# A change to a kernel

A Trainium2 kernel in Tile for eight cores. Each change is traced through the code before it is run; then its result is given, and at the end why.

## The reference

~~~python
import jax, jax.numpy as jnp
from jax import lax
import numpy as np
D_MODEL = 1024
BATCH = 1
SEQ = 1024
DEPTH = 1
D_MIX = D_MODEL
D_A = D_MIX // 2
D_B = D_MIX - D_A
N_HEADS_A = 4
HEAD_DIM_A = D_A // N_HEADS_A
CHUNK = 128
N_GROUPS_B = 4
GROUP_DIM_B = D_B // N_GROUPS_B
D_IN = 3 * D_A + 2 * D_B
EPS = 1e-6
kernel_name = "hybrid_gmlp_fnet_encoder_layer"
def rms_norm(x, g):
    xf = x.astype(jnp.float32)
    ms = jnp.mean(xf * xf, axis=-1, keepdims=True)
    return (xf * lax.rsqrt(ms + EPS)).astype(x.dtype) * g
def layer_norm(x, g, b):
    xf = x.astype(jnp.float32)
    mu = jnp.mean(xf, axis=-1, keepdims=True)
    var = jnp.mean(jnp.square(xf - mu), axis=-1, keepdims=True)
    return ((xf - mu) * lax.rsqrt(var + EPS)).astype(x.dtype) * g + b
def spatial_gating(u, v, w_s, b_s, ln_g, ln_b):
    bsz, s, _ = u.shape
    v = layer_norm(v, ln_g, ln_b)
    vc = v.reshape(bsz, s // CHUNK, CHUNK, N_HEADS_A, HEAD_DIM_A)
    mixed = jnp.einsum('hpq,bcqhd->bcphd', w_s, vc) + b_s.T[None, None, :, :, None]
    return u * mixed.reshape(bsz, s, D_A)
def fourier_mix(z, w_f, b_f):
    bsz, s, _ = z.shape
    zg = z.reshape(bsz, s, N_GROUPS_B, GROUP_DIM_B).astype(jnp.float32)
    f = jnp.fft.fftn(zg, axes=(1, 3), norm="ortho").real.astype(z.dtype)
    y = jnp.einsum('bsgc,gce->bsge', f, w_f) + b_f
    return y.reshape(bsz, s, D_B)
def setup_float32(seed: int = 0) -> dict:
    key = jax.random.key(0)
    ks = jax.random.split(key, 16)
    f32 = jnp.float32
    x = jax.random.normal(ks[0], (BATCH, SEQ, D_MODEL), f32)
    pre_g = 1.0 + 0.02 * jax.random.normal(ks[1], (DEPTH, D_MODEL), f32)
    post_g = 1.0 + 0.02 * jax.random.normal(ks[2], (DEPTH, D_MODEL), f32)
    w_in = jax.random.normal(ks[3], (DEPTH, D_MODEL, D_IN), f32) * D_MODEL ** -0.5
    ln_g = 1.0 + 0.02 * jax.random.normal(ks[4], (DEPTH, D_A), f32)
    ln_b = 0.02 * jax.random.normal(ks[5], (DEPTH, D_A), f32)
    w_s = jax.random.normal(ks[6], (DEPTH, N_HEADS_A, CHUNK, CHUNK), f32) * CHUNK ** -0.5
    b_s = 0.02 * jax.random.normal(ks[7], (DEPTH, N_HEADS_A, CHUNK), f32)
    w_f = jax.random.normal(ks[8], (DEPTH, N_GROUPS_B, GROUP_DIM_B, GROUP_DIM_B), f32) * GROUP_DIM_B ** -0.5
    b_f = 0.02 * jax.random.normal(ks[9], (DEPTH, N_GROUPS_B, GROUP_DIM_B), f32)
    w_out = jax.random.normal(ks[10], (DEPTH, D_MIX, D_MODEL), f32) * D_MIX ** -0.5
    return {"x": x, "pre_g": pre_g, "post_g": post_g, "w_in": w_in,
            "ln_g": ln_g, "ln_b": ln_b, "w_s": w_s, "b_s": b_s,
            "w_f": w_f, "b_f": b_f, "w_out": w_out}
def reference_float32(x, pre_g, post_g, w_in, ln_g, ln_b, w_s, b_s, w_f, b_f, w_out):
    for l in range(DEPTH):
        h = rms_norm(x, pre_g[l])
        p = jnp.einsum('bsd,de->bse', h, w_in[l])
        u_a, v_a, g_a, z_b, g_b = jnp.split(
            p, [D_A, 2 * D_A, 3 * D_A, 3 * D_A + D_B], axis=-1)
        a = spatial_gating(jax.nn.gelu(u_a, approximate=False),
                           jax.nn.gelu(v_a, approximate=False),
                           w_s[l], b_s[l], ln_g[l], ln_b[l]) * jax.nn.silu(g_a)
        b = fourier_mix(z_b, w_f[l], b_f[l]) * jax.nn.silu(g_b)
        y = jnp.einsum('bse,ed->bsd', jnp.concatenate([a, b], axis=-1), w_out[l])
        x = x + rms_norm(y, post_g[l])
    return x
_first_inputs = setup_float32
def setup_float32(seed=0):
    import zlib
    import numpy as np
    out = dict(_first_inputs(seed))
    spreads = {}
    factors = {}
    for name, (base, spread) in spreads.items():
        noise = np.random.default_rng([zlib.crc32(name.encode()), seed]).standard_normal(out[name].shape)
        drawn = base * np.exp(spread * noise) if base else spread * noise
        out[name] = __import__('jax').numpy.asarray(drawn.astype(out[name].dtype))
    for name, factor in factors.items():
        out[name] = (out[name] * factor).astype(out[name].dtype)
    return out
_narrow_inputs = setup_float32
def setup_float32(seed=0):
    out = dict(_narrow_inputs(seed))
    wider = {'post_g': 4.42, 'ln_g': 7.21, 'ln_b': 6.11, 'b_s': 6.78, 'b_f': 4.28}
    for name, times in wider.items():
        mean = out[name].mean()
        out[name] = (mean + times * (out[name] - mean)).astype(out[name].dtype)
    return out
_drawn_inputs = setup_float32
def setup_float32(seed=0):
    import zlib
    import numpy as np
    out = dict(_drawn_inputs(seed))
    spreads = {}
    factors = {}
    for name, (base, spread) in spreads.items():
        noise = np.random.default_rng([zlib.crc32(name.encode()), seed]).standard_normal(out[name].shape)
        drawn = base * np.exp(spread * noise) if base else spread * noise
        out[name] = __import__('jax').numpy.asarray(drawn.astype(out[name].dtype))
    for name, factor in factors.items():
        out[name] = (out[name] * factor).astype(out[name].dtype)
    return out
def setup_inputs():
    return {k: jnp.asarray(v).astype(jnp.bfloat16) for k, v in setup_float32(0).items()}
def reference(**inputs):
    out = reference_float32(**{k: v.astype(jnp.float32) for k, v in inputs.items()})
    return jax.tree.map(lambda v: v.astype(jnp.bfloat16), out)
~~~

## The kernel

This version passes the check below.

~~~python
import numpy as np
import ml_dtypes
import concourse.bass as bass
from concourse import mybir
from concourse.libnrt import PhysicalAddress, get_dma_mask_from_physical, logical_to_physical_core_id
BF = mybir.dt.bfloat16
F32 = mybir.dt.float32
ACT = mybir.ActivationFunctionType
ALU = mybir.AluOpType
ENG = mybir.EngineType
EPS = 1e-6
N = 1024
GROUP = [list(range(8))]
ARMS = 512
def input_shard_spec():
    half = (None, "core_a", None, None)
    return {
        "w_s": half,
        "w_f": half,
        "b_s": (None, "core_a", None),
        "b_f": (None, "core_a", None),
        "ln_g": (None, "core_a"),
        "ln_b": (None, "core_a"),
    }
def _tables():
    n = np.arange(N)
    seq = np.zeros((8, 128, 4, 258))
    low = np.zeros((8, 8, 258))
    for r in range(8):
        k = 128 * r + np.arange(129)
        ang = 2 * np.pi * ((n[:, None] * k[None, :]) % N) / N
        both = np.concatenate([np.cos(ang), np.sin(ang)], axis=1)
        for d in range(4):
            q = r ^ d
            seq[r, 1:, d] = both[q * 128 + 1:q * 128 + 128]
            low[r, d * 2] = (both[q * 128] + both[(7 - q) * 128]) / 2
            low[r, d * 2 + 1] = (both[q * 128] - both[(7 - q) * 128]) / 2
    d = np.arange(128)
    a2 = 2 * np.pi * ((d[:, None] * d[None, :]) % 128) / 128
    k = 1.0 / np.sqrt(N * 128.0)
    chan = np.concatenate([np.cos(a2) * k, -np.sin(a2) * k, np.eye(128)], axis=1)
    bf = ml_dtypes.bfloat16
    return seq.reshape(8 * 128, 4 * 258).astype(bf), low.reshape(64, 258).astype(bf), chan.astype(bf)
PIECES = [
    (0, 2, 3, 1),
    (0, 4, 5, 1),
    (0, 6, 7, 1),
    (0, 1, 4, 2),
    (0, 5, 8, 2),
    (1, 1, 4, 1),
    (1, 4, 7, 2),
    (1, 5, 8, 2),
]
EARLY = (2, 4)
def _core(arm, rank):
    logical = arm.logical - arm.logical % 8 + rank
    phys = logical_to_physical_core_id(logical, arm.node_id_4, trn_type="TRN2")
    pa = PhysicalAddress.from_phys(phys, node_id=arm.node_id_4)
    return pa, get_dma_mask_from_physical(arm.pa.phys, phys)
def kernel(tc, ins, outs):
    nc = tc.nc
    out = outs[0]
    seq_np, low_np, chan_np = _tables()
    seq_d = nc.inline_tensor(seq_np, name="seq_dft")
    low_d = nc.inline_tensor(low_np, name="low_dft")
    chan_d = nc.inline_tensor(chan_np, name="chan_dft")
    x_d = ins["x"][0]
    w_in = ins["w_in"][0]
    w_out = ins["w_out"][0]
    with (
        tc.sbuf_pool(name="sb", bufs=1) as sb,
        tc.psum_pool(name="ps", bufs=1) as ps,
    ):
        def S(shape, dt, name):
            return sb.tile(shape, dt, name=name)
        zall = S([128, 4, 512], BF, "zall")
        stall = S([128, 2, 2, 6], F32, "stall")
        yrecv = S([128, N], BF, "yrecv")
        oall = S([128, 8, N], BF, "oall")
        with (
            tc.collective(
                replica_groups=GROUP,
                shared_outs=[zall[:], stall[:], yrecv[:], oall[:]],
                sems=14,
            ) as cc,
            tc.manual_schedule(engines={ENG.PE, ENG.Activation, ENG.DVE, ENG.SP, ENG.Pool}),
        ):
            _body(tc, ins, out, cc, S, ps, seq_d, low_d, chan_d, x_d, w_in, w_out, zall, stall, yrecv, oall)
def _body(tc, ins, out, cc, S, ps, seq_d, low_d, chan_d, x_d, w_in, w_out, zall, stall, yrecv, oall):
    nc = tc.nc
    z_sem, st_sem, done, y_sems, o_sems = cc.sems[0], cc.sems[1], cc.sems[2], cc.sems[3:6], cc.sems[6:14]
    def send(rank_of, dst, src, sem, split=None, block=False):
        for arm in tc.SwitchCoreId([ENG.Pool], n=ARMS):
            me = arm.logical % 8
            transfers = []
            used = 0
            for t, (target, d) in enumerate(rank_of(me)):
                pa, mask = _core(arm, target)
                if split:
                    mask &= split[t]
                used |= mask
                piece = src(d) if callable(src) else src
                transfers.append(
                    bass.RemoteDMATransfer(
                        dma_engine_mask=mask,
                        srcs=[piece],
                        dsts=[bass.Dst(dst(d), rid=pa.rid, pnc=pa.pnc, write_sem=sem.sem)],
                        alu_op=bass.HOSTGEN_ALU_COPY,
                    )
                )
            cc.remote_dma_fused(transfers, local_sem=done)
            cc.wait_inc(done, bin(used).count("1"), acquire_for_writing=[piece], block_collective=block)
    ident = S([128, 128], BF, "ident")
    chan = S([128, 256], BF, "chan")
    vecs = S([12, 128], BF, "vecs")
    x = S([128, 2, N], BF, "x")
    wz = S([128, 8, 256], BF, "wz")
    wvu = S([128, 8, 2, 256], BF, "wvu")
    wg = S([128, 8, 2, 256], BF, "wg")
    ws = S([128, 2, 128], BF, "ws")
    wf = S([128, 2, 128], BF, "wf")
    lnb = S([1, 256], BF, "lnb")
    bs = S([1, 256], BF, "bs")
    seq = S([128, 4, 258], BF, "seq")
    low = S([128, 258], BF, "low")
    zlow = S([128, 256], BF, "zlow")
    wo = S([128, 4, N], BF, "wo")
    pog = S([128, N], BF, "pog")
    nc.scalar.dma_start(out=ident[:], in_=chan_d[:, 256:384])
    nc.scalar.dma_start(out=ws[:], in_=ins["w_s"][0].rearrange("h p q -> p h q"))
    nc.scalar.dma_start(out=vecs[0:8, :], in_=ins["pre_g"][0].rearrange("(j p) -> j p", p=128))
    nc.scalar.dma_start(out=lnb[:], in_=ins["ln_b"][0:1, :])
    nc.scalar.dma_start(out=bs[:], in_=ins["b_s"].rearrange("l h p -> l (h p)"))
    one = S([128, 128], BF, "one")
    mh = S([128, 2], F32, "mh")
    nc.vector.memset(mh[:], -0.5)
    nc.vector.memset(one[:], 1.0)
    junk = S([128, 2], BF, "junk")
    nc.scalar.activation(junk[:], mh[:], ACT.Gelu)
    sp_pid = nc.sync.partition_id()
    nc.sync.dma_start(out=x[:, 0, :], in_=x_d[bass.ds(896 - sp_pid * 128, 128), :])
    nc.sync.dma_start(out=x[:, 1, :], in_=x_d[bass.ds(sp_pid * 128, 128), :])
    sp_half = nc.sync.snap((sp_pid // 4) * 256)
    w4 = w_in.rearrange("(j p) (t e) -> p j t e", p=128, e=512)
    def load_w(dst, j, t):
        nc.sync.dma_start(out=dst, in_=w4[:, j:j + 4, t, bass.ds(sp_half, 256)])
    for j in (0, 4):
        load_w(wz[:, j:j + 4, :], j, 3)
    for j in (0, 4):
        load_w(wvu[:, j:j + 4, 1, :], j, 1)
        load_w(wvu[:, j:j + 4, 0, :], j, 0)
    for j in (0, 4):
        load_w(wg[:, j:j + 4, 0, :], j, 2)
        if j == 0:
            load_w(wg[:, j:j + 4, 1, :], j, 4)
    def bank(name):
        return ps.tile([128, 512], F32, name=name, tag="proj", bufs=4)
    def trbank(name):
        return ps.tile([128, 8, 128], BF, name=name, tag="tr", bufs=2)
    def ybank(c):
        return ps.tile([128, 512], F32, name="y_ps%d" % c, tag="y", bufs=2)
    sq = S([128, N], BF, "sq")
    ssx = S([128, 2], F32, "ssx")
    rst = S([128, 2], F32, "rst")
    hrst = S([128, 2], F32, "hrst")
    vt = S([128, 12], F32, "vt")
    hT = S([128, 2, 8, 128], BF, "hT")
    mirror = S([128, 128], BF, "mirror")
    zs = S([128, 2, 256], BF, "zs")
    warm = ybank(0)
    for _ in range(28):
        nc.tensor.matmul(warm[:, 0:128], one[:], one[:], start=True, stop=True)
    vt_ps = trbank("vt_ps")
    nc.tensor.transpose(vt_ps[:, 0, 0:8], vecs[0:8, :], ident[0:8, 0:8])
    nc.vector.tensor_copy(vt[:, 0:8], vt_ps[:, 0, 0:8])
    def square(i):
        nc.scalar.activation(sq[:], x[:, i, :], ACT.Square, scale=1.0 / 32, accum_out=ssx[:, i:i + 1])
    def x_half(i, j, tag, act=False):
        xt_ps = ps.tile([128, 8, 128], BF, name="xt_ps", tag=tag, bufs=2)
        for k in range(4):
            nc.tensor.transpose(xt_ps[:, k, :], x[:, i, (j + k) * 128:(j + k + 1) * 128], ident[:])
        if act:
            for k in range(j, j + 4):
                nc.scalar.activation(hT[:, i, k, :], xt_ps[:, k - j, :], ACT.Copy, scale=vt[:, k:k + 1])
        else:
            nc.vector.tensor_tensor(
                hT[:, i, j:j + 4, :], xt_ps[:, 0:4, :], vt[:, j:j + 4].unsqueeze(2).to_broadcast([128, 4, 128]), ALU.mult
            )
    wst = S([128, 2, 128], BF, "wst")
    mc = S([128, 3, 256], BF, "mc")
    rw = S([1, 256], BF, "rw")
    tb = S([128, 256], BF, "tb")
    def const_wst():
        t = ps.tile([128, 8, 128], BF, name="wst_ps", tag="y", bufs=2)
        for h in range(2):
            nc.tensor.transpose(t[:, h, :], ws[:, h, :], ident[:])
        nc.vector.tensor_copy(wst[:], t[:, 0:2, :])
    def const_vt():
        p = trbank("vt2_ps")
        nc.tensor.transpose(p[:, 0, 0:12], vecs[:], ident[0:12, 0:12])
        nc.vector.tensor_copy(vt[:, 8:12], p[:, 0, 8:12])
    def const_m():
        p = ybank(1)
        for i in range(2):
            nc.tensor.matmul(p[:, i * 256:(i + 1) * 256], chan[:, i * 128:(i + 1) * 128], wf[:].rearrange("p g e -> p (g e)"), start=True, stop=True)
        nc.scalar.copy(mc[:, 0:2, :].rearrange("p a b -> p (a b)"), p[:])
        nc.scalar.activation(mc[:, 2, :], p[:, 256:512], ACT.Copy, scale=-1.0)
    def const_rw():
        p = ybank(0)
        nc.tensor.matmul(p[0:1, 0:256], one[:, 0:1], wst[:].rearrange("p h q -> p (h q)"), start=True, stop=True)
        nc.scalar.copy(rw[:], p[0:1, 0:256])
    def const_tb():
        p = ybank(1)
        for h in range(2):
            sl = slice(h * 128, h * 128 + 128)
            nc.tensor.matmul(p[:, sl], lnb[:, sl], rw[:, sl], start=True, stop=False)
            nc.tensor.matmul(p[:, sl], one[0:1, 0:128], bs[:, sl], start=False, stop=True)
        nc.scalar.copy(tb[:], p[:, 0:256])
    z_ps = [bank("z_ps%d" % i) for i in range(2)]
    def z_half(i, j0):
        for j in range(j0, j0 + 4):
            nc.tensor.matmul(z_ps[i][:, 0:256], hT[:, i, j, :], wz[:, j, :], start=(j == 0), stop=(j == 7))
    nc.gpsimd.memset(low[:], 0.0)
    nc.gpsimd.memset(zlow[:], 0.0)
    nc.gpsimd.tensor_copy(mirror[:, 0:1], ident[:, 0:1])
    nc.gpsimd.tensor_copy(mirror[:, 1:128], ident[:, 127:0:-1])
    square(0)
    x_half(0, 0, "tr")
    x_half(0, 4, "tr")
    x_half(1, 4, "y", act=True)
    square(1)
    x_half(1, 0, "tr")
    z_half(0, 0)
    const_wst()
    nc.vector.tensor_scalar(rst[:], ssx[:], EPS, None, ALU.add)
    nc.gpsimd.tensor_tensor(rst[:], rst[:], mh[:], ALU.pow)
    z_half(0, 4)
    z_half(1, 0)
    z_half(1, 4)
    nc.vector.tensor_scalar(hrst[:], rst[:], 0.5, None, ALU.mult)
    for i in range(2):
        nc.scalar.activation(zs[:, i, :], z_ps[i][:, 0:256], ACT.Copy, scale=rst[:, i:i + 1])
    def fold():
        nc.tensor.matmul(z_ps[0][:, 256:512], mirror[:], zs[:, 0, :], start=True, stop=True)
        for t, op in enumerate((ALU.add, ALU.subtract)):
            nc.vector.tensor_tensor(zall[:, 0, t * 256:(t + 1) * 256], zs[:, 1, :], z_ps[0][:, 256:512], op)
        send(
            lambda me: [(me ^ d, d) for d in (1, 2, 3)],
            lambda d: zall[:, d, :],
            zall[:, 0, :],
            z_sem,
            split=[0x1F, 0x3E0, 0x7C00],
        )
        cc.wait_inc(z_sem, 15, acquire=[zall[:, 1:4, :]])
        nc.gpsimd.memset(wg[0:1, 4, 1, 0:1], 0.0)
        load_w(wg[:, 4:8, 1, :], 4, 4)
        nc.sync.dma_start(out=chan[:], in_=chan_d[:, 0:256])
        nc.sync.dma_start(out=wf[:], in_=ins["w_f"][0].rearrange("g c e -> c g e"))
        nc.sync.dma_start(out=vecs[8:10, :], in_=ins["ln_g"][0].rearrange("(j p) -> j p", p=128))
        nc.sync.dma_start(out=vecs[10:12, :], in_=ins["b_f"][0])
        nc.sync.dma_start(out=low[0:8, :], in_=low_d[bass.ds(sp_pid * 8, 8), :])
        nc.sync.dma_start(out=seq[:].rearrange("p j k -> p (j k)"), in_=seq_d[bass.ds(sp_pid * 128, 128), :])
        nc.sync.dma_start(out=zlow[0:8, :], in_=zall[0:1].rearrange("o d (t c) -> o (d t) c", t=2))
    def load_wo(j):
        nc.sync.dma_start(out=wo[:, j:j + 2, :], in_=w_out[bass.ds(sp_half + j * 256, 256), :].rearrange("(j p) e -> p j e", p=128))
    vu = S([128, 2, 512], BF, "vu")
    mv = S([128, 2, 2], F32, "mv")
    vr = S([128, 2], F32, "vr")
    vn = S([128, 2, 256], BF, "vn")
    th = S([128, 2, 512], BF, "th")
    sig = S([128, 2, 512], BF, "sig")
    sg = S([128, 2, 512], BF, "sg")
    us = S([128, 2, 256], BF, "us")
    sgT = S([128, 2, 256], BF, "sgT")
    mx = S([128, 2, 256], BF, "mx")
    aT = S([128, 2, 256], BF, "aT")
    bT = S([128, 2, 256], BF, "bT")
    def proj(banks, w, i, j0):
        for j in range(j0, j0 + 4):
            nc.tensor.matmul(banks[i][:], hT[:, i, j, :], w[:, j].rearrange("p t e -> p (t e)"), start=(j == 0), stop=(j == 7))
    vps = [bank("vu_ps%d" % i) for i in range(2)]
    for e in (256, 0):
        for i in range(2):
            for j in range(4):
                nc.tensor.matmul(vps[i][:, e:e + 256], hT[:, i, j, :], wvu[:, j, e // 256, :], start=(e > 0 and j == 0), stop=False)
            if e == 0 and i == 0:
                fold()
        if e:
            const_rw()
    const_tb()
    for i in range(2):
        proj(vps, wvu, i, 4)
        nc.scalar.activation(vu[:, i, :], vps[i][:], ACT.Gelu, scale=rst[:, i:i + 1])
        nc.vector.bn_stats(stall[:, i, 0, :], vu[:, i, 256:512])
    send(
        lambda me: [(7 - me, 0), (7 - me, 1)],
        lambda i: stall[:, 1 - i, 1, :],
        lambda i: stall[:, i, 0, :],
        st_sem,
        split=[0xFF, 0xFF00],
    )
    cc.wait_inc(st_sem, 8, acquire=[stall[:, :, 1, :]])
    nc.gpsimd.memset(wo[0:1, 0:3:2, 0:1], 0.0)
    load_wo(0)
    load_wo(2)
    nc.sync.dma_start(out=pog[:], in_=ins["post_g"][0:1, :].to_broadcast([128, N]))
    gps = [bank("g_ps0"), None]
    def act_gate(i):
        nc.scalar.activation(th[:, i, :], gps[i][:], ACT.Tanh, scale=hrst[:, i:i + 1])
    proj(gps, wg, 0, 0)
    for t in range(2):
        for j in range(4, 8):
            sl = slice(t * 256, t * 256 + 256)
            nc.tensor.matmul(gps[0][:, sl], hT[:, 0, j, :], wg[:, j, t, :], start=False, stop=(t == 1 and j == 7))
    act_gate(0)
    const_vt()
    const_m()
    def norm_v():
        for k in range(2):
            nc.vector.bn_aggr(mv[:, k, :], stall[:, k].rearrange("p a b -> p (a b)"))
        nc.vector.tensor_scalar(vr[:], mv[:, :, 1], EPS, None, ALU.add)
        nc.gpsimd.tensor_tensor(vr[:], vr[:], mh[:], ALU.pow)
    def scale_v():
        for k in range(2):
            nc.vector.tensor_scalar(vn[:, k, :], vu[:, k, 256:512], mv[:, k, 0:1], vr[:, k:k + 1], ALU.subtract, ALU.mult)
    def gate(i):
        nc.vector.tensor_scalar(sig[:, i, :], th[:, i, :], 1.0, hrst[:, i:i + 1], ALU.add, ALU.mult)
        nc.vector.tensor_tensor(sg[:, i, :], sig[:, i, :], gps[i][:], ALU.mult)
    def gate_u(i):
        nc.vector.tensor_tensor(us[:, i, :], sg[:, i, 0:256], vu[:, i, 0:256], ALU.mult)
    def gate_tr(i, part):
        t = trbank("gt_ps")
        for h in range(2):
            a = us[:, i, h * 128:(h + 1) * 128] if part == 0 else sg[:, i, 256 + h * 128:384 + h * 128]
            nc.tensor.transpose(t[:, h, :], a, ident[:])
        t = t[:, 0:2, :].rearrange("p a b -> p (a b)")
        if part:
            nc.scalar.copy(sgT[:, i, :], t)
        return t
    uv = S([128, 2, 258], BF, "uv")
    def dft(g):
        p = bank("uv_ps")
        for d in range(4):
            for t in range(2):
                sl = slice(t * 129, t * 129 + 129)
                lhs = zall[:, d, t * 256 + g * 128:t * 256 + g * 128 + 128]
                nc.tensor.matmul(p[:, sl], lhs, seq[:, d, sl], start=(d == 0 and t == 0), stop=False)
        nc.tensor.matmul(p[:, 0:258], zlow[:, g * 128:g * 128 + 128], low[:], start=False, stop=True)
        nc.scalar.copy(uv[:, g, :], p[:, 0:258])
    def mix(i, m):
        for h in range(2):
            nc.tensor.matmul(m[:, i * 256 + h * 128:i * 256 + h * 128 + 128], vn[:, i, h * 128:(h + 1) * 128], wst[:, h, :], start=True, stop=True)
    def chan_mix(i, p):
        for g in range(2):
            sl = slice(i * 256 + g * 128, i * 256 + g * 128 + 128)
            ml = slice(g * 128, g * 128 + 128)
            u = uv[:, g, 0:128] if i else uv[:, g, 128:0:-1]
            v = uv[:, g, 129:257] if i else uv[:, g, 257:129:-1]
            nc.tensor.matmul(p[:, sl], mc[:, 0, ml], u, start=True, stop=False)
            nc.tensor.matmul(p[:, sl], mc[:, 1 if i else 2, ml], v, start=False, stop=True)
    def mixed(i, m):
        for h in range(2):
            sl = slice(h * 128, h * 128 + 128)
            nc.vector.scalar_tensor_tensor(mx[:, i, sl], m[:, i * 256 + h * 128:i * 256 + h * 128 + 128], vt[:, 8 + h:9 + h], tb[:, sl], ALU.mult, ALU.add)
    def a_part(i, t):
        nc.vector.tensor_tensor(aT[:, i, :], mx[:, i, :], t, ALU.mult)
    def b_part(i, p):
        for g in range(2):
            sl = slice(g * 128, g * 128 + 128)
            nc.vector.scalar_tensor_tensor(bT[:, i, sl], p[:, i * 256 + g * 128:i * 256 + g * 128 + 128], vt[:, 10 + g:11 + g], sgT[:, i, sl], ALU.add, ALU.mult)
    def y_mm(i, y, sl, j, last):
        l = aT[:, i, j * 128:(j + 1) * 128] if j < 2 else bT[:, i, (j - 2) * 128:(j - 1) * 128]
        nc.tensor.matmul(y[:, 0:sl.stop - sl.start], l, wo[:, j, sl], start=(j == 0), stop=last)
    norm_v()
    gate(0)
    gate_u(0)
    scale_v()
    gps[1] = bank("g_ps1")
    proj(gps, wg, 1, 0)
    dft(0)
    dft(1)
    gate_tr(0, 1)
    t = gate_tr(0, 0)
    m = bank("mix_ps")
    mix(0, m)
    mix(1, m)
    mixed(0, m)
    a_part(0, t)
    mixed(1, m)
    proj(gps, wg, 1, 4)
    halves = [slice(0, 256), slice(256, 512)]
    for sl in halves:
        nc.scalar.activation(th[:, 1, sl], gps[1][:, sl], ACT.Tanh, scale=hrst[:, 1:2])
    for sl in halves:
        nc.scalar.activation(sig[:, 1, sl], th[:, 1, sl], ACT.Identity, scale=hrst[:, 1:2], bias=hrst[:, 1:2])
    p = bank("b_ps")
    chan_mix(0, p)
    chan_mix(1, p)
    b_part(0, p)
    for sl in halves:
        nc.vector.tensor_tensor(sg[:, 1, sl], sig[:, 1, sl], gps[1][:, sl], ALU.mult)
    gate_u(1)
    ysend = S([128, N], BF, "ysend")
    cols = [slice(0, 512), slice(512, 768), slice(768, 1024)]
    y0 = [ybank(0), ybank(1), bank("y_ps2")]
    def y_part(i, y, c):
        for j in range(4):
            y_mm(i, y[c], cols[c], j, i == 0 and j == 3)
    for c, sl in enumerate(cols):
        y_part(0, y0, c)
        nc.scalar.copy(ysend[:, sl], y0[c][:, 0:sl.stop - sl.start])
        send(lambda me: [(7 - me, 0)], lambda d: yrecv[:, sl], ysend[:, sl], y_sems[c], block=c == 2)
        if c == 1:
            gate_tr(1, 1)
            t = gate_tr(1, 0)
    a_part(1, t)
    b_part(1, p)
    for c, sl in enumerate(cols):
        cc.wait_inc(y_sems[c], 8, acquire=[yrecv[:, sl]])
    ssy = S([128, 4], F32, "ssy")
    yr = S([128, 1], F32, "yr")
    yg = S([128, N], BF, "yg")
    yn = S([128, N], BF, "yn")
    o = S([128, N], BF, "o")
    h = [slice(0, 512), slice(512, 1024)]
    h = [slice(0, 512), slice(512, 1024)]
    y1 = [bank("y1_ps%d" % c) for c in range(3)]
    pid = nc.partition_id(engines={ENG.SP, ENG.Activation})
    def receive(c):
        w = cols[c].stop - cols[c].start
        nc.tensor.matmul(y1[c][:, 0:w], ident[:], yrecv[:, cols[c]], start=False, stop=True)
        nc.scalar.activation(sq[:, cols[c]], y1[c][:, 0:w], ACT.Square, scale=1.0 / 32, accum_out=ssy[:, c:c + 1])
    def gain(c):
        nc.vector.tensor_tensor(yg[:, cols[c]], y1[c][:, 0:cols[c].stop - cols[c].start], pog[:, cols[c]], ALU.mult)
    y_part(1, y1, 0)
    y_part(1, y1, 1)
    receive(0)
    gain(0)
    receive(1)
    y_part(1, y1, 2)
    receive(2)
    nc.vector.tensor_tensor(ssy[:, 3:4], ssy[:, 0:1], ssy[:, 1:2], ALU.add)
    nc.vector.scalar_tensor_tensor(yr[:], ssy[:, 2:3], EPS, ssy[:, 3:4], ALU.add, ALU.add)
    nc.gpsimd.tensor_tensor(yr[:], yr[:], mh[:, 0:1], ALU.pow)
    gain(1)
    gain(2)
    nc.scalar.activation(yn[:, h[1]], yg[:, h[1]], ACT.Copy, scale=yr[:])
    for sl in (slice(0, 256), slice(256, 512)):
        nc.vector.scalar_tensor_tensor(o[:, sl], yg[:, sl], yr[:], x[:, 1, sl], ALU.mult, ALU.add)
    nc.vector.tensor_tensor(o[:, h[1]], yn[:, h[1]], x[:, 1, h[1]], ALU.add)
    rows = out[0].rearrange("(r p) e -> p r e", p=128)
    for arm in tc.SwitchCoreId([ENG.Pool], n=ARMS):
        me = arm.logical % 8
        if me:
            pa, mask = _core(arm, 0)
            parts = [slice(0, 256), slice(256, 512), h[1]] if me in EARLY else h
            for sl in parts:
                c = sl.start // 512
                sem = [s for s, (k, r0, r1, step) in zip(o_sems, PIECES) if k == c and me in range(r0, r1, step)][0]
                cc.remote_dma_fused(
                    [
                        bass.RemoteDMATransfer(
                            dma_engine_mask=mask,
                            srcs=[o[:, sl]],
                            dsts=[bass.Dst(oall[:, me, sl], rid=pa.rid, pnc=pa.pnc, write_sem=sem.sem)],
                            alu_op=bass.HOSTGEN_ALU_COPY,
                        )
                    ],
                    local_sem=done,
                )
                cc.wait_inc(done, bin(mask).count("1"), acquire_for_writing=[o[:, sl]], block_collective=sl is h[1])
        else:
            for sem, (c, r0, r1, step) in zip(o_sems, PIECES):
                inc = sum((16 if r < 4 else 8) * (2 if c == 0 and r in EARLY else 1) for r in range(r0, r1, step))
                cc.wait_inc(sem, inc, acquire=[oall[:, r, h[c]] for r in range(r0, r1, step)])
    with tc.If(pid == 0):
        nc.sync.dma_start(out=out[0, 0:128, :], in_=o[:])
        for c, r0, r1, step in PIECES:
            eng = nc.sync if r0 % 2 else nc.scalar
            eng.dma_start(out=rows[:, r0:r1:step, h[c]], in_=oall[:, r0:r1:step, h[c]])
~~~

## The check

Each version is built for the chip and then run in the instruction-level simulator with its race detector on. The run must end, and the outputs must be finite and agree with the reference within bounds. A version can fail by a data race, a semaphore race, a deadlock, NaN or inf, wrong values, a read of memory that it has not written, or a refusal by the build. The simulator fills memory that was never written with NaN and refuses most reads of bytes that still belong to an earlier tile. Tile gives a tile its slot at its first write; tiles of one tag take their slots in the order in which the code first writes them, while other ready work may be reordered; a deadlock over slots is found when the kernel is built. The race detector takes semaphore waits and drains, with what follows from them, as order. Queue order serves between TensorE's matmuls and transposes, except in the row-tile case below; on another engine it does not order a compute instruction's write after an earlier compute instruction's read, whatever the distance. It also counts as data races, when nothing orders them, two engines on one PSUM bank and 32-partition quadrant, reads included; two matmuls from different row tiles of one tiling mode into one bank and quadrant; and two Pool instructions in which different Q7 cores both read or both write the same 16 partitions, the cores being counted from each operand's start partition. A wait on an engine's compute instruction covers its earlier compute instructions. Most reads of SBUF or PSUM bytes last written under another tensor's name are refused, padding included.

## Change 1, to the kernel above

~~~diff
--- before.py
+++ after.py
@@ -74,19 +74,21 @@
         def S(shape, dt, name):
             return sb.tile(shape, dt, name=name)
         zall = S([128, 4, 512], BF, "zall")
+        zlow = S([128, 256], BF, "zlow")
+        nc.vector.memset(zlow[:], 0.0)
         stall = S([128, 2, 2, 6], F32, "stall")
         yrecv = S([128, N], BF, "yrecv")
         oall = S([128, 8, N], BF, "oall")
         with (
             tc.collective(
                 replica_groups=GROUP,
-                shared_outs=[zall[:], stall[:], yrecv[:], oall[:]],
+                shared_outs=[zall[:], zlow[:], stall[:], yrecv[:], oall[:]],
                 sems=14,
             ) as cc,
             tc.manual_schedule(engines={ENG.PE, ENG.Activation, ENG.DVE, ENG.SP, ENG.Pool}),
         ):
-            _body(tc, ins, out, cc, S, ps, seq_d, low_d, chan_d, x_d, w_in, w_out, zall, stall, yrecv, oall)
-def _body(tc, ins, out, cc, S, ps, seq_d, low_d, chan_d, x_d, w_in, w_out, zall, stall, yrecv, oall):
+            _body(tc, ins, out, cc, S, ps, seq_d, low_d, chan_d, x_d, w_in, w_out, zall, zlow, stall, yrecv, oall)
+def _body(tc, ins, out, cc, S, ps, seq_d, low_d, chan_d, x_d, w_in, w_out, zall, zlow, stall, yrecv, oall):
     nc = tc.nc
     z_sem, st_sem, done, y_sems, o_sems = cc.sems[0], cc.sems[1], cc.sems[2], cc.sems[3:6], cc.sems[6:14]
     def send(rank_of, dst, src, sem, split=None, block=False):
@@ -119,18 +121,18 @@
     wg = S([128, 8, 2, 256], BF, "wg")
     ws = S([128, 2, 128], BF, "ws")
     wf = S([128, 2, 128], BF, "wf")
-    lnb = S([1, 256], BF, "lnb")
-    bs = S([1, 256], BF, "bs")
+    lnb = S([2, 256], BF, "lnb")
+    rwb = S([2, 256], BF, "rwb")
     seq = S([128, 4, 258], BF, "seq")
     low = S([128, 258], BF, "low")
-    zlow = S([128, 256], BF, "zlow")
     wo = S([128, 4, N], BF, "wo")
     pog = S([128, N], BF, "pog")
     nc.scalar.dma_start(out=ident[:], in_=chan_d[:, 256:384])
     nc.scalar.dma_start(out=ws[:], in_=ins["w_s"][0].rearrange("h p q -> p h q"))
     nc.scalar.dma_start(out=vecs[0:8, :], in_=ins["pre_g"][0].rearrange("(j p) -> j p", p=128))
-    nc.scalar.dma_start(out=lnb[:], in_=ins["ln_b"][0:1, :])
-    nc.scalar.dma_start(out=bs[:], in_=ins["b_s"].rearrange("l h p -> l (h p)"))
+    nc.vector.memset(lnb[:], 1.0)
+    nc.scalar.dma_start(out=lnb[0:1, :], in_=ins["ln_b"][0:1, :])
+    nc.scalar.dma_start(out=rwb[1:2, :], in_=ins["b_s"].rearrange("l h p -> l (h p)"))
     one = S([128, 128], BF, "one")
     mh = S([128, 2], F32, "mh")
     nc.vector.memset(mh[:], -0.5)
@@ -151,8 +153,10 @@
         load_w(wvu[:, j:j + 4, 0, :], j, 0)
     for j in (0, 4):
         load_w(wg[:, j:j + 4, 0, :], j, 2)
-        if j == 0:
-            load_w(wg[:, j:j + 4, 1, :], j, 4)
+        load_w(wg[:, j:j + 4, 1, :], j, 4)
+    nc.sync.dma_start(out=vecs[8:10, :], in_=ins["ln_g"][0].rearrange("(j p) -> j p", p=128))
+    nc.sync.dma_start(out=vecs[10:12, :], in_=ins["b_f"][0])
+    nc.sync.dma_start(out=low[0:8, :], in_=low_d[bass.ds(sp_pid * 8, 8), :])
     def bank(name):
         return ps.tile([128, 512], F32, name=name, tag="proj", bufs=4)
     def trbank(name):
@@ -188,7 +192,6 @@
             )
     wst = S([128, 2, 128], BF, "wst")
     mc = S([128, 3, 256], BF, "mc")
-    rw = S([1, 256], BF, "rw")
     tb = S([128, 256], BF, "tb")
     def const_wst():
         t = ps.tile([128, 8, 128], BF, name="wst_ps", tag="y", bufs=2)
@@ -208,22 +211,23 @@
     def const_rw():
         p = ybank(0)
         nc.tensor.matmul(p[0:1, 0:256], one[:, 0:1], wst[:].rearrange("p h q -> p (h q)"), start=True, stop=True)
-        nc.scalar.copy(rw[:], p[0:1, 0:256])
+        nc.vector.tensor_copy(rwb[0:1, :], p[0:1, 0:256])
     def const_tb():
         p = ybank(1)
         for h in range(2):
             sl = slice(h * 128, h * 128 + 128)
-            nc.tensor.matmul(p[:, sl], lnb[:, sl], rw[:, sl], start=True, stop=False)
-            nc.tensor.matmul(p[:, sl], one[0:1, 0:128], bs[:, sl], start=False, stop=True)
-        nc.scalar.copy(tb[:], p[:, 0:256])
+            nc.tensor.matmul(p[:, sl], lnb[:, sl], rwb[:, sl], start=True, stop=True)
+        return p
     z_ps = [bank("z_ps%d" % i) for i in range(2)]
     def z_half(i, j0):
         for j in range(j0, j0 + 4):
             nc.tensor.matmul(z_ps[i][:, 0:256], hT[:, i, j, :], wz[:, j, :], start=(j == 0), stop=(j == 7))
     nc.gpsimd.memset(low[:], 0.0)
-    nc.gpsimd.memset(zlow[:], 0.0)
     nc.gpsimd.tensor_copy(mirror[:, 0:1], ident[:, 0:1])
     nc.gpsimd.tensor_copy(mirror[:, 1:128], ident[:, 127:0:-1])
+    const_wst()
+    const_rw()
+    tb_ps = const_tb()
     square(0)
     x_half(0, 0, "tr")
     x_half(0, 4, "tr")
@@ -231,7 +235,7 @@
     square(1)
     x_half(1, 0, "tr")
     z_half(0, 0)
-    const_wst()
+    nc.scalar.copy(tb[:], tb_ps[:, 0:256])
     nc.vector.tensor_scalar(rst[:], ssx[:], EPS, None, ALU.add)
     nc.gpsimd.tensor_tensor(rst[:], rst[:], mh[:], ALU.pow)
     z_half(0, 4)
@@ -251,16 +255,19 @@
             z_sem,
             split=[0x1F, 0x3E0, 0x7C00],
         )
-        cc.wait_inc(z_sem, 15, acquire=[zall[:, 1:4, :]])
-        nc.gpsimd.memset(wg[0:1, 4, 1, 0:1], 0.0)
-        load_w(wg[:, 4:8, 1, :], 4, 4)
+        send(
+            lambda me: [(me ^ d, d * 2 + t) for d in (1, 2, 3) for t in range(2)],
+            lambda k: zlow[k:k + 1, :],
+            lambda k: zall[0:1, 0, (k % 2) * 256:(k % 2) * 256 + 256],
+            z_sem,
+            split=[3 << 2 * k for k in range(6)],
+        )
+        cc.wait_inc(z_sem, 27, acquire=[zall[:, 1:4, :], zlow[2:8, :]])
+        nc.gpsimd.memset(seq[0:1, 0, 0:1], 0.0)
+        nc.sync.dma_start(out=zlow[0:2, :], in_=zall[0:1, 0, :].rearrange("o (t c) -> o t c", t=2))
+        nc.sync.dma_start(out=seq[:].rearrange("p j k -> p (j k)"), in_=seq_d[bass.ds(sp_pid * 128, 128), :])
         nc.sync.dma_start(out=chan[:], in_=chan_d[:, 0:256])
         nc.sync.dma_start(out=wf[:], in_=ins["w_f"][0].rearrange("g c e -> c g e"))
-        nc.sync.dma_start(out=vecs[8:10, :], in_=ins["ln_g"][0].rearrange("(j p) -> j p", p=128))
-        nc.sync.dma_start(out=vecs[10:12, :], in_=ins["b_f"][0])
-        nc.sync.dma_start(out=low[0:8, :], in_=low_d[bass.ds(sp_pid * 8, 8), :])
-        nc.sync.dma_start(out=seq[:].rearrange("p j k -> p (j k)"), in_=seq_d[bass.ds(sp_pid * 128, 128), :])
-        nc.sync.dma_start(out=zlow[0:8, :], in_=zall[0:1].rearrange("o d (t c) -> o (d t) c", t=2))
     def load_wo(j):
         nc.sync.dma_start(out=wo[:, j:j + 2, :], in_=w_out[bass.ds(sp_half + j * 256, 256), :].rearrange("(j p) e -> p j e", p=128))
     vu = S([128, 2, 512], BF, "vu")
@@ -285,9 +292,6 @@
                 nc.tensor.matmul(vps[i][:, e:e + 256], hT[:, i, j, :], wvu[:, j, e // 256, :], start=(e > 0 and j == 0), stop=False)
             if e == 0 and i == 0:
                 fold()
-        if e:
-            const_rw()
-    const_tb()
     for i in range(2):
         proj(vps, wvu, i, 4)
         nc.scalar.activation(vu[:, i, :], vps[i][:], ACT.Gelu, scale=rst[:, i:i + 1])
@@ -313,8 +317,6 @@
             sl = slice(t * 256, t * 256 + 256)
             nc.tensor.matmul(gps[0][:, sl], hT[:, 0, j, :], wg[:, j, t, :], start=False, stop=(t == 1 and j == 7))
     act_gate(0)
-    const_vt()
-    const_m()
     def norm_v():
         for k in range(2):
             nc.vector.bn_aggr(mv[:, k, :], stall[:, k].rearrange("p a b -> p (a b)"))
@@ -371,43 +373,43 @@
     def y_mm(i, y, sl, j, last):
         l = aT[:, i, j * 128:(j + 1) * 128] if j < 2 else bT[:, i, (j - 2) * 128:(j - 1) * 128]
         nc.tensor.matmul(y[:, 0:sl.stop - sl.start], l, wo[:, j, sl], start=(j == 0), stop=last)
-    norm_v()
-    gate(0)
-    gate_u(0)
-    scale_v()
     gps[1] = bank("g_ps1")
     proj(gps, wg, 1, 0)
+    proj(gps, wg, 1, 4)
+    act_gate(1)
+    gate(0)
+    norm_v()
+    gate_u(0)
+    const_vt()
     dft(0)
     dft(1)
+    scale_v()
+    const_m()
     gate_tr(0, 1)
     t = gate_tr(0, 0)
     m = bank("mix_ps")
     mix(0, m)
     mix(1, m)
+    nc.vector.tensor_scalar(sig[:, 1, :], th[:, 1, :], 1.0, hrst[:, 1:2], ALU.add, ALU.mult)
     mixed(0, m)
     a_part(0, t)
-    mixed(1, m)
-    proj(gps, wg, 1, 4)
-    halves = [slice(0, 256), slice(256, 512)]
-    for sl in halves:
-        nc.scalar.activation(th[:, 1, sl], gps[1][:, sl], ACT.Tanh, scale=hrst[:, 1:2])
-    for sl in halves:
-        nc.scalar.activation(sig[:, 1, sl], th[:, 1, sl], ACT.Identity, scale=hrst[:, 1:2], bias=hrst[:, 1:2])
     p = bank("b_ps")
     chan_mix(0, p)
     chan_mix(1, p)
     b_part(0, p)
-    for sl in halves:
-        nc.vector.tensor_tensor(sg[:, 1, sl], sig[:, 1, sl], gps[1][:, sl], ALU.mult)
+    nc.vector.tensor_tensor(sg[:, 1, :], sig[:, 1, :], gps[1][:], ALU.mult)
     gate_u(1)
+    mixed(1, m)
     ysend = S([128, N], BF, "ysend")
     cols = [slice(0, 512), slice(512, 768), slice(768, 1024)]
     y0 = [ybank(0), ybank(1), bank("y_ps2")]
-    def y_part(i, y, c):
-        for j in range(4):
+    def y_part(i, y, c, js=range(4)):
+        for j in js:
             y_mm(i, y[c], cols[c], j, i == 0 and j == 3)
+    for c in range(3):
+        y_part(0, y0, c, (0, 1))
     for c, sl in enumerate(cols):
-        y_part(0, y0, c)
+        y_part(0, y0, c, (2, 3))
         nc.scalar.copy(ysend[:, sl], y0[c][:, 0:sl.stop - sl.start])
         send(lambda me: [(7 - me, 0)], lambda d: yrecv[:, sl], ysend[:, sl], y_sems[c], block=c == 2)
         if c == 1:
~~~

### Trace

1. The hunks in order.
 - `zlow` becomes a collective shared output, zeroed on DVE before the collective.
 - `lnb` and `rwb` become [2,256]. `bs` goes, and a memset of `lnb` plus two row DMAs are added.
 - All `wg`, `vecs[8:12]` and `low[0:8]` loads move to the early SP block.
 - `rw` goes. `const_rw` copies on DVE into `rwb[0:1]`, and `const_tb` uses one K=2 matmul per head and returns its bank.
 - The Pool memset of `zlow` goes. `const_wst`, `const_rw` and `const_tb` (tag `y`) move before `square(0)`, and the `tb` copy follows `z_half(0, 0)`.
 - `fold` gains a second send (six pieces, `z_sem` 15 to 27), a Pool memset of `seq`, and a two-row `zlow` DMA.
 - `const_vt`, `const_m`, the second gate projection, `mixed(1)` and the j=0,1 output matmuls move.

2. `zlow`: can a peer's write land before the memset? The memset stands before `tc.collective`, which lists `zlow[:]` in `shared_outs`. How entry signals readiness is not printed. The memset does precede it in the traced code, and the tile is named and written before any reader. Nothing printed shows a fault.

3. `lnb` and `rwb`. `nc.vector.memset(lnb[:], 1.0)` precedes the DMA to `lnb[0:1, :]`, so Tile orders the two writes and leaves row 0 = ln_b, row 1 = 1. `rwb` row 1 is b_s by DMA, row 0 comes from `tensor_copy(rwb[0:1, :], p[0:1, 0:256])`. The product is ln_b[m]·rw[n] + 1·b_s[n], the old sum. Each head is one `start=True` matmul on its own 128 columns; the second clears bits, not data, and nothing accumulates afterwards.

4. Early loads. `vecs[8:12]` touches other rows than `vecs[0:8]`, and `const_vt` reads all twelve later. Removing the Pool memset of `wg` removes only a delay: rows 4 to 7 of t=1 are now written once, before `proj`.

5. `low`: which write comes last? The new line `nc.sync.dma_start(out=low[0:8, :], in_=low_d[...])` stands in the load block, before `def bank`. The line `nc.gpsimd.memset(low[:], 0.0)` is an unchanged context line standing after `z_half` is defined, so later in traced order. Before the change the DMA was inside `fold`, after the memset; now the order is reversed. Both name the same tile, so Tile records the write-after-write and makes the Pool memset wait for the DMA. This is ordered, so not a race, and SP waits for nothing from that memset, so there is no cycle. The final content of `low` is zero in all 128 partitions, and no other line writes it.

6. What reads it. `dft` ends with `matmul(p[:, 0:258], zlow[:, ...], low[:], start=False, stop=True)`. With `low` zero, that matmul adds zero. Do the `seq` terms already contain those rows? `_tables` fills `seq[r, 1:, d]` only, so partition 0 of every `seq` block is zero. Row 0 of the four folded blocks carries sequence positions 128·q and 128·(7−q), for d = 0 to 3: eight of the 1024 positions. Their whole contribution to the sequence DFT is lost, on every core.

7. Size. Eight of 1024 positions carry about 1/128 of the energy, an error near 9 % of `f` in rms. It passes through `w_f` and the gate into `b`. The `a` half comes from gelu times a mixed value and is probably smaller, so `y` is off by several percent. After the norm and the residual that is roughly 5 % of the output. bf16 rounding is well under 1 %. The bounds are not printed, but this is far outside rounding.

8. The new send. For d=1..3 and t=0,1, k runs 2..7; the masks are 0x3, 0xC, 0x30, 0xC0, 0x300, 0xC00. The first send's counts of 5+5+5 = 15 imply that all those bits are set in the mask, so six pieces give 12, and 15+12 = 27 equals the wait. `done` is awaited with 12. The row from `me ^ d` lands at `zlow[2d+t]`, matching `low[r, d*2+t]`. `acquire_for_writing` names only the last piece, but nothing later writes `zall[:, 0]`. The local DMA has source [1,2,256] for a [2,256] target, the same form as the former [1,8,256] for [8,256]. Whether one row may be split over two engines is not printed.

9. Tag `y`, two slots: warm, wst, rw, tb, then `xt_ps`. rw needs warm finished, tb needs the wst copy, and `xt_ps` needs the DVE copy of rw; none waits on later work. `tb_ps` is freed by the ACT copy after `square(1)`, before `const_m` and `y0`.

10. Tag `proj`, four slots. g0 and g1 follow z0 and z1, the two `uv_ps` follow vu0 and vu1, and mix takes a slot freed by g0 or a `uv_ps`. With g1, mix and `b_ps` live, a fourth remains for `y_ps2`. g1 is freed by the `sg` product and mix by `mixed(1, m)`, both before `y1`. `b_ps` ends at `b_part(1, p)`. No cycle appears.

11. The tail: `y_part(0, y0, c, (0, 1))` reads `aT[:, 0]`, written by `a_part(0, t)`; j=2,3 read `bT[:, 0]` after `b_part(0, p)`. `start` is still only at j=0, in three separate banks. `sig[:, 1, :]` is (th+1)·hrst, as in the Identity form.

12. Weighing. The reversed `low` load and memset is certain on every schedule and leaves finite, wrong Fourier terms. The one-row split over two engines and the collective entry are only unprinted possibilities. The forecast is a run that ends and then disagrees with the reference.

Verdict before the run: it gives wrong values (chance of passing: 5 in 100).

### Result

The version gave wrong values.

~~~text
AssertionError: relative error 4.777313e-02 > 2e-2
assert 0.04777313437649974 < 0.02
~~~

## Trying a fix

Steps 5 and 6 found it: the relative error 4.777313e-02, against the bound 2e-2, is the lost `low` term of `dft`. The early `low[0:8, :]` load set it off. The repair must put the Pool memset before that load, which keeps the load early.

~~~diff
--- before.py
+++ after.py
@@ -157,4 +157,5 @@
     nc.sync.dma_start(out=vecs[8:10, :], in_=ins["ln_g"][0].rearrange("(j p) -> j p", p=128))
     nc.sync.dma_start(out=vecs[10:12, :], in_=ins["b_f"][0])
+    nc.gpsimd.memset(low[:], 0.0)
     nc.sync.dma_start(out=low[0:8, :], in_=low_d[bass.ds(sp_pid * 8, 8), :])
     def bank(name):
@@ -223,5 +224,4 @@
         for j in range(j0, j0 + 4):
             nc.tensor.matmul(z_ps[i][:, 0:256], hT[:, i, j, :], wz[:, j, :], start=(j == 0), stop=(j == 7))
-    nc.gpsimd.memset(low[:], 0.0)
     nc.gpsimd.tensor_copy(mirror[:, 0:1], ident[:, 0:1])
     nc.gpsimd.tensor_copy(mirror[:, 1:128], ident[:, 127:0:-1])
~~~

`low` is zeroed first, then rows 0 to 7 receive the table, so `zlow` times `low` restores the eight positions. The load now waits for one Pool memset, which waits for nothing, so no cycle arises and no count or space changes. The run already reached the comparison, so races or deadlocks are unlikely. A second wrong value hidden under the first remains possible, but the lost term accounts for about the whole error. Chance of passing: 93 in 100.

The patched version passed the check.

The run confirms that order of the two `low` writes was the only fault the check could see; nothing was run on a chip. The patch cures it: the table rows now survive the zeroing, and the early load stays. It turns one wait round: the load now waits for the Pool memset, where the memset had waited for the load. The load could instead stand after the old memset line, still ahead of `square(0)`. That the lost term makes "about the whole error" was an estimate; no run measured it.

## Why change 1 failed

Where two writes cover the same bytes of one tile, Tile orders them as the code gives them. It keeps that order and does not judge it, so a later zeroing of the whole tile is a legal, race-free erasure of an earlier partial load. Before the change the load sat inside `fold`, which is called well after the memset, and that position protected the table. A chip would be harmed as well, since the same program zeroes the same table.

The trace in hindsight. The forecast was right, and by the real cause. Step 5 decided it by setting the early DMA against an unchanged context line, and step 6 showed that `seq` lacks those rows. Step 7's estimate, "roughly 5 % of the output", agrees with the reported 0.0478, though its remark that the other half is smaller was a guess. Recounts hold: 5+5+5 = 15, six pieces of two bits give 12, 15+12 = 27. One inference in step 8 is too wide: the first send's masks show nothing of bit 4 for `me ^ 2` or of bits 8 and 9 for `me ^ 3`, so its 15 does not imply that those bits are set. The 16 that `inc` counts for each `r < 4` sending to core 0 fits full masks within a half, and the patched version passed with the 27.

The one-row split over two engines and the `zlow` entry, left open in steps 2 and 8, stopped nothing in the check. The patched version keeps both and passes.

To carry over. When a load is hoisted earlier, look for an initialising memset of the same tile that stays behind: Tile keeps the traced order of the two writes, so a whole-tile memset now placed after a partial load erases it without any race.
